# A change to a kernel

A Trainium2 kernel in Tile for eight cores. Each change is traced through the code before it is run; then its result is given, and at the end why.

## The inputs

From the reference program:

~~~python
D_MODEL = 1024
BATCH = 1
SEQ = 512
DEPTH = 2
CHUNK = 128
A_GROUPS = 4
A_GROUP_DIM = 128
A_WIDTH = A_GROUPS * A_GROUP_DIM
DIL_WINDOWS = (128, 512, 2048)
DIL_RATES = (1, 4, 16)
N_DIL = 3
B_HEADS = 8
B_HEAD_DIM = 64
B_WIDTH = B_HEADS * B_HEAD_DIM
ROPE_DIM = B_HEAD_DIM // 4
ROPE_THETA = 500000.0
C_WIDTH = 512
C_KERNEL = 31
D_WIDTH = 512
D_KERNEL = 3
D_FF = -(-8 * D_MODEL // (3 * 256)) * 256
EPS = 1e-6
NEG_INF = -1e30
AB_IN = 2 * A_WIDTH + 3 * N_DIL * B_HEADS * B_HEAD_DIM
AB_OUT = A_WIDTH + B_WIDTH
CD_IN = 2 * C_WIDTH + 3 * D_WIDTH
CD_OUT = C_WIDTH + D_WIDTH
N_AB = (DEPTH + 1) // 2
N_CD = DEPTH // 2
kernel_name = 'hybrid_gmlp_dilattn_conformer_shortconv'
_drawn_inputs = setup_float32
def setup_float32(seed: int = 0) -> dict:
    key = jax.random.key(0)
    ks = jax.random.split(key, 24)
    f32 = jnp.float32
    def nrm(k, shape, scale):
        return jax.random.normal(k, shape, f32) * scale
    def gain(k, shape):
        return 1.0 + 0.05 * jax.random.normal(k, shape, f32)
    return {
        'x': jax.random.normal(ks[0], (BATCH, SEQ, D_MODEL), f32),
        'ab_norm_g': gain(ks[1], (N_AB, D_MODEL)),
        'ab_w_in': nrm(ks[2], (N_AB, D_MODEL, AB_IN), D_MODEL ** -0.5),
        'sgu_norm_g': gain(ks[3], (N_AB, A_WIDTH)),
        'sgu_norm_b': nrm(ks[4], (N_AB, A_WIDTH), 0.02),
        'sgu_w': nrm(ks[5], (N_AB, A_GROUPS, CHUNK, CHUNK), 0.5 * CHUNK ** -0.5),
        'sgu_bias': gain(ks[6], (N_AB, A_GROUPS, CHUNK)),
        'q_norm_g': gain(ks[7], (N_AB, N_DIL, B_HEAD_DIM)),
        'k_norm_g': gain(ks[8], (N_AB, N_DIL, B_HEAD_DIM)),
        'ab_w_out': nrm(ks[9], (N_AB, AB_OUT, D_MODEL), AB_OUT ** -0.5),
        'cd_norm_g': gain(ks[10], (N_CD, D_MODEL)),
        'cd_w_in': nrm(ks[11], (N_CD, D_MODEL, CD_IN), D_MODEL ** -0.5),
        'conv_c_w': nrm(ks[12], (N_CD, C_KERNEL, C_WIDTH), C_KERNEL ** -0.5),
        'conv_c_b': nrm(ks[13], (N_CD, C_WIDTH), 0.02),
        'c_ln_g': gain(ks[14], (N_CD, C_WIDTH)),
        'c_ln_b': nrm(ks[15], (N_CD, C_WIDTH), 0.02),
        'conv_d_w': nrm(ks[16], (N_CD, D_KERNEL, D_WIDTH), D_KERNEL ** -0.5),
        'cd_w_out': nrm(ks[17], (N_CD, CD_OUT, D_MODEL), CD_OUT ** -0.5),
        'ffn_norm_g': gain(ks[18], (DEPTH, D_MODEL)),
        'ffn_w_gate': nrm(ks[19], (DEPTH, D_MODEL, D_FF), D_MODEL ** -0.5),
        'ffn_w_up': nrm(ks[20], (DEPTH, D_MODEL, D_FF), D_MODEL ** -0.5),
        'ffn_w_down': nrm(ks[21], (DEPTH, D_FF, D_MODEL), D_FF ** -0.5),
    }
def setup_float32(seed=0):
    import zlib
    import numpy as np
    out = dict(_drawn_inputs(seed))
    spreads = {}
    factors = {'sgu_norm_g': 5.646,
     'sgu_norm_b': 26.966,
     'q_norm_g': 8.0,
     'k_norm_g': 8.0,
     'conv_c_b': 4.637,
     'c_ln_g': 3.362,
     'c_ln_b': 8.0,
     'sgu_bias': 3.072}
    for name, (base, spread) in spreads.items():
        noise = np.random.default_rng([zlib.crc32(name.encode()), seed]).standard_normal(out[name].shape)
        drawn = base * np.exp(spread * noise) if base else spread * noise
        out[name] = __import__('jax').numpy.asarray(drawn.astype(out[name].dtype))
    for name, factor in factors.items():
        out[name] = (out[name] * factor).astype(out[name].dtype)
    return out
def setup_inputs():
    return {k: jnp.asarray(v).astype(jnp.bfloat16) for k, v in setup_float32(0).items()}
~~~

## The kernel

This version passes the check below. Parts that the changes do not touch are left out, as marked.

~~~python
import numpy as np
import ml_dtypes
import concourse.bass as bass
from concourse import mybir
BF = mybir.dt.bfloat16
F32 = mybir.dt.float32
I32 = mybir.dt.int32
AF = mybir.ActivationFunctionType
ALU = mybir.AluOpType
AX = mybir.AxisListType
A8 = ("core_a", "core_b", "hbm")
A4 = ("core_a", "core_b")
GROUPS = [list(range(8))]
EPS = 1e-6
NEG = -1e30
S = 512
H = 256
MT = [128, 128, 96]
MAGIC = float(0x5F3759DF)
def input_shard_spec():
    return {
        "sgu_norm_g": (None, A8),
# ... lines 23 to 38 left out
def _tables():
    ident = np.eye(128, dtype=np.float32)
    ones = np.ones((128, 128), np.float32)
    tri = (np.arange(128)[:, None] <= np.arange(128)[None, :]).astype(np.float32)
    p = np.arange(128)
    cs, b, i = p // 64, (p % 64) // 32, p % 32
    kj = np.arange(128)[None, :]
    cols = [ones, tri]
    for s in range(2):
        for pair in range(2):
            m = np.full((128, 256), NEG, np.float32)
            qb = (4 * i + 2 * pair + cs)[:, None]
            m[:, :128][(kj >= qb) & ((2 * s + b)[:, None] > 0)] = 0
            m[:, 128:][kj <= qb] = 0
            cols.append(m)
        nk = 64 * (s + 1)
        kk = np.arange(nk)[None, :]
        qi = (64 * s + p % 64)[:, None]
        cols.append(np.where(kk <= qi, 0, NEG))
        cols.append(np.where((kk <= qi) & ((kk - qi) % 4 == 0), 0, NEG))
    t2 = np.concatenate(cols, 1).astype(ml_dtypes.bfloat16)
    inv = 500000.0 ** (-np.arange(8, dtype=np.float32) * 2.0 / 16)
    ang = np.arange(S, dtype=np.float32)[:, None] * inv[None, :].astype(np.float32)
    c, sn = np.cos(ang), np.sin(ang)
    cs16 = np.concatenate([c, c, -sn, sn], 1).astype(np.float32)
    tf = cs16.reshape(4, 128, 32).transpose(1, 0, 2).reshape(128, 128)
    return ident.astype(ml_dtypes.bfloat16), t2, np.ascontiguousarray(tf)
def kernel(tc, ins, outs):
    nc = tc.nc
# ... lines 68 to 71 left out
    d2 = nc.inline_tensor(t2np, name="tab2")
    d3 = nc.inline_tensor(tfnp, name="tabf")
    from contextlib import ExitStack
    with ExitStack() as es:
        pool = es.enter_context(tc.sbuf_pool(name="sb", bufs=1))
        pp = es.enter_context(tc.psum_pool(name="pp", bufs=8))
        def T(name, shape, dt=BF, tag=None):
            return pool.tile(shape, dt, name=name, tag=tag or name)
        def TT(tag, shape, bufs, dt=BF):
            return pool.tile(shape, dt, name=tag, tag=tag, bufs=bufs)
        def PS(name, shape=(128, 512), dt=F32):
            return pp.tile(list(shape), dt, name=name, tag="ps")
        act, dve, pe, gp, sp = nc.scalar, nc.vector, nc.tensor, nc.gpsimd, nc.sync
        E = mybir.EngineType
# ... lines 86 to 88 left out
        w1 = T("w1", [128, 8, 11, 64])
# ... lines 90 to 92 left out
        def ld_w1g(g):
            sp.dma_start(out=w1[:, :, g, :], in_=src[:, :, g, bass.ds(pid * 64, 64)])
# ... lines 95 to 98 left out
        ident = T("ident", [128, 128])
# ... lines 100 to 109 left out
        gp.dma_start(out=vr[0:8], in_=ins["ab_norm_g"][0].rearrange("(k p) -> k p", p=128))
        for i in range(2):
            gp.dma_start(out=vr[8 + 2 * i : 9 + 2 * i], in_=qn_[i : i + 2].rearrange("a d -> (a d)").unsqueeze(0))
            gp.dma_start(out=vr[9 + 2 * i : 10 + 2 * i], in_=kn_[i : i + 2].rearrange("a d -> (a d)").unsqueeze(0))
        mh = T("mh", [128, 4], F32)
        gp.memset(mh[:], -0.5)
        gbc = T("gbc", [128, 2, 3, 64])
        gp.dma_start(out=gbc[:, 0].rearrange("p a d -> p (a d)"), in_=qn_.rearrange("a d -> (a d)").unsqueeze(0).to_broadcast([128, 192]))
        gp.dma_start(out=gbc[:, 1].rearrange("p a d -> p (a d)"), in_=kn_.rearrange("a d -> (a d)").unsqueeze(0).to_broadcast([128, 192]))
        tabf = T("tabf", [128, 4, 32], F32)
        gp.dma_start(out=tabf[:].rearrange("p a b -> p (a b)"), in_=d3[:, :])
        tab2 = T("tab2s", [128, 256 + 640 + 768])
        sp.dma_start(out=tab2[:], in_=d2[:, :])
        ones, tri = tab2[:, 0:128], tab2[:, 128:256]
        for g in (8, 9, 10):
            ld_w1g(g)
        sgw = T("sgw", [128, 128])
        sp.dma_start(out=sgw[:], in_=ins["sgu_w"][0, 0])
        lng = T("lng", [128, 64])
        sp.dma_start(out=lng[:], in_=ins["sgu_norm_g"][0:1, :].to_broadcast([128, 64]))
        lnb = T("lnb", [128, 64])
        sp.dma_start(out=lnb[:], in_=ins["sgu_norm_b"][0:1, :].to_broadcast([128, 64]))
        vb = T("vb", [41, 128])
        vb_loads = [
# ... lines 134 to 175 left out
        def hold(t):
            dve.memset(t, 0.0)
        def late_ffn0():
            hold(wo[0][0:1, 0, 0:1])
            hold(wo[0][64:65, 0, 0:1])
            hold(wg[0][0:1, 0, 0:1])
            ld_wo(0)
            ld_gu(0, 0)
            ld_gu(0, 1)
            ld_down(0)
# ... lines 186 to 194 left out
        def late_gu(i):
            t = (wg, wu)[i][1]
            hold(t[0:1, 0, 0:1])
            hold(t[0:1, 4, 0:1])
            ld_gu(1, i)
        def late_down():
            wd[1] = T("wd1", [128, 3, 1024], tag="w1")
            hold(wd[1][0:1, 0:3, 0:1])
            ld_down(1)
        s2 = ins["cd_w_in"][0].rearrange("(k p) (g c) -> p k g c", p=128, g=5)
        QA, QC = T("QA", [128, 512]), T("QC", [128, 512])
        kz = [T(f"kz{g}", [128, 512]) for g in range(3)]
        gp.memset(kz[0][64:128], 0.0)
        gp.memset(kz[1][0:64], 0.0)
        gp.memset(kz[2][64:128], 0.0)
        gp.memset(QC[64:128], 0.0)
        CC = T("CC", [128, 544])
        gp.memset(CC[:, 0:32], 0.0)
        EE = T("EE", [128, 514])
        gp.memset(EE[0:64, :], 0.0)
        gp.memset(EE[64:128, 0:2], 0.0)
        WC = T("WC", [128, 16, 64])
        WD = T("WD", [128, 3, 64])
        gp.memset(WC[64:128, 0], 0.0)
        gp.memset(WD[0:64], 0.0)
        shared = []
        recv = {}
        def R(name, shape, dt=BF):
            recv[name] = T(name, shape, dt)
            shared.append(recv[name][:])
        for s in range(2):
            R(f"r_st{s}", [128, 8, 4], F32)
            for nm in ("h0", "x1", "a0", "x2", "h1", "x3", "a1"):
                if nm != "a1" or s == 0:
                    R(f"r_{nm}{s}", [128, 8, H])
# ... lines 230 to 236 left out
        cc = es.enter_context(
            tc.collective(replica_groups=GROUPS, shared_outs=shared, sems=len(shared))
        )
        sems = dict(zip(recv, cc.sems))
        es.enter_context(tc.manual_schedule(engines={E.PE, E.Activation, E.DVE, E.Pool}))
        def bcast(name, in_ap, **kw):
            dst = recv[name]
            inc = cc.remote_dma_broadcast_einops(dst[:], in_ap, remote_sem=sems[name], **kw)
            cc.wait_inc(sems[name], inc, acquire=[dst[:]])
            return dst
        AG = dict(repeat="R p f -> S p R f")
# ... lines 248 to 262 left out
        ss = T("ss", [128, 4], F32)
        r0 = T("r0", [128, 4], F32)
        hT = [T(f"hT{s}", [128, 8, H]) for s in range(2)]
        g0 = T("g0", [128, 12], F32)
        gA = T("gA", [128, 2], F32)
        pt_, dx = {}, {}
        def gains():
# ... lines 270 to 275 left out
            dve.memset(gA[64:80, 0:1], 1.0)
        def xsq(n):
            scr = TT("xsq", [128, 1024], 2)
            if n % 2 == 0:
                act.activation(scr[:], xt[n][:], AF.Square, accum_out=ss[:, n : n + 1])
            else:
                dve.tensor_tensor_reduce(scr[:], xt[n][:], xt[n][:], 1.0, 0.0, ALU.mult, ALU.add, ss[:, n : n + 1])
        def xr(n):
            dve.tensor_scalar(ss[:, n : n + 1], ss[:, n : n + 1], 1.0 / 1024, EPS, op0=ALU.mult, op1=ALU.add)
            gp.tensor_tensor(r0[:, n : n + 1], ss[:, n : n + 1], mh[:, 0:1], op=ALU.pow)
            dx[n] = T(f"dx{n}", [128, 128])
            dve.tensor_scalar(dx[n][:], ident[:], r0[:, n : n + 1], None, op0=ALU.mult)
        def xtr(n):
            for j in range(2):
                pt = PS(f"pt{n}{j}", (128, 4, 128))
                pt_[n, j] = pt
                for k in range(4):
                    kk = 4 * j + k
                    pe.matmul(pt[:, k], xt[n][:, 128 * kk : 128 * kk + 128], dx[n][:], start=True, stop=True)
        def xevac(n):
            s, o = n // 2, 128 * (n % 2)
            for k in range(4):
                act.activation(hT[s][:, k, o : o + 128], pt_[n, 0][:, k], AF.Copy, scale=g0[:, k : k + 1])
            dve.tensor_tensor(
                hT[s][:, 4:8, o : o + 128], pt_[n, 1][:], g0[:, 4:8].unsqueeze(2).to_broadcast([128, 4, 128]), op=ALU.mult
            )
        gp6 = T("gp6", [128, 6, 16], F32)
        cg = T("cg", [128, 4, 6, 16], F32)
        sg = T("sg", [128, 4, 6, 16], F32)
        def rope_tables():
            for o, (w, a, c) in ((0, (0, 0, 2)), (2, (1, 0, 2)), (4, (0, 2, 1)), (5, (1, 2, 1))):
                dve.tensor_copy(gp6[:, o : o + c, :], gbc[:, w, a : a + c, 0:16])
            dve.tensor_tensor(
                cg[:],
                tabf[:, :, 0:16].unsqueeze(2).to_broadcast([128, 4, 6, 16]),
                gp6[:].unsqueeze(1).to_broadcast([128, 4, 6, 16]),
                op=ALU.mult,
            )
            for o in (0, 8):
                dve.tensor_tensor(
                    sg[:, :, :, o : o + 8],
                    tabf[:, :, 16 + o : 24 + o].unsqueeze(2).to_broadcast([128, 4, 6, 8]),
                    gp6[:, :, 8 - o : 16 - o].unsqueeze(1).to_broadcast([128, 4, 6, 8]),
                    op=ALU.mult,
                )
        pq = {}
        def qk(s):
            for b in range(2):
                pq[2 * s + b] = PS(f"pq{2 * s + b}", (128, 6, 64))
            for k in range(8):
                wv = w1[:, k, 2:8, :].rearrange("p (a b) c -> p a b c", a=2)
                for b in range(2):
                    l = hT[s][:, k, 128 * b : 128 * b + 128]
                    o = pq[2 * s + b]
                    pe.matmul(o[:, 0:4], l, wv[:, :, 0:2, :], start=(k == 0), stop=(k == 7), skip_group_check=True)
                    pe.matmul(o[:, 4:6], l, wv[:, :, 2, :], start=False, stop=(k == 7), skip_group_check=True)
        qss = T("qss", [128, 2, 12], F32)
        qrs = {}
        qn = {}
        def qk_sq(s):
            for b in range(2):
                n = 2 * s + b
                sq = TT("qsq", [128, 6, 64], 2, F32)
                act.activation(sq[:], pq[n][:], AF.Square)
                dve.tensor_reduce(qss[:, s, 6 * b : 6 * b + 6], sq[:], AX.X, ALU.add)
        def qk_rs(s):
            dve.tensor_scalar(qss[:, s], qss[:, s], 1.0 / 64, EPS, op0=ALU.mult, op1=ALU.add)
            qrs[s] = rsqrt(f"qrs{s}", qss[:, s])
        def qk_rope(n):
            s, b = n // 2, n % 2
            rs = qrs[s][:, 6 * b : 6 * b + 6]
            q = T(f"qn{n}", [128, 6, 64])
            qn[n] = q
            p = pq[n]
            t1 = TT("rt1", [128, 6, 16], 2, F32)
            t2 = TT("rt2", [128, 6, 16], 2, F32)
            dve.tensor_tensor(t1[:], p[:, :, 0:16], cg[:, n], op=ALU.mult)
            for o in (0, 8):
                dve.tensor_tensor(t2[:, :, o : o + 8], p[:, :, 8 - o : 16 - o], sg[:, n, :, o : o + 8], op=ALU.mult)
            dve.tensor_tensor(t1[:], t1[:], t2[:], op=ALU.add)
            dve.tensor_tensor(q[:, :, 16:64], p[:, :, 16:64], rs.unsqueeze(2).to_broadcast([128, 6, 48]), op=ALU.mult)
            dve.tensor_tensor(q[:, :, 0:16], t1[:], rs.unsqueeze(2).to_broadcast([128, 6, 16]), op=ALU.mult)
        def qk_T(s):
            pA = PS(f"ptqa{s}", (128, 2, H), BF)
            pB = PS(f"ptqb{s}", (128, 2, H), BF)
# ... lines 361 to 374 left out
        v0 = T("v0", [128, 4, 64])
        v12 = T("v12", [128, 4, 128])
        pu_ = {}
        def uv_mm(s):
            p = PS(f"puv{s}", (128, 2, 128))
            pu_[s] = p
            for b in range(2):
                for k in range(8):
                    pe.matmul(
                        p[:, b], hT[s][:, k, 128 * b : 128 * b + 128],
                        w1[:, k, 0:2, :].rearrange("p a b -> p (a b)"), start=(k == 0), stop=(k == 7),
                    )
        def uv_ev(s):
            act.activation(uv[:, 2 * s : 2 * s + 2, :], pu_[s][:], AF.Gelu)
        def v_mm(s):
            p0 = PS(f"pv0{s}", (128, 2, 64))
            for b in range(2):
                for k in range(8):
                    pe.matmul(p0[:, b], hT[s][:, k, 128 * b : 128 * b + 128], w1[:, k, 8, :], start=(k == 0), stop=(k == 7))
            p1 = PS(f"pv{s}", (128, 4, 128))
            r = slice(64 * s, 64 * s + 64)
            for c in range(4):
                for k in range(8):
                    pe.matmul(
                        p1[r, c], hT[s][:, k, c:H:4], w1[:, k, 9:11, :].rearrange("p a b -> p (a b)"),
                        start=(k == 0), stop=(k == 7), tile_position=(0, 64 * s),
                    )
            act.copy(v0[:, 2 * s : 2 * s + 2, :], p0[:])
            act.copy(v12[r], p1[r])
        st = T("st", [128, 2, 4], F32)
        vsq = T("vsq", [128, 64], F32)
        rst = {}
        wT = T("wT", [128, 128])
        xres = T("xres", [128, 512], F32)
        hid = T("hid", [128, 512])
        fv = T("fv", [128, 41], F32)
        def sgu_stats(s):
            dve.tensor_reduce(st[:, s, 0:2], uv[:, 2 * s : 2 * s + 2, 64:128], AX.X, ALU.add)
            dve.tensor_scalar(st[:, s, 0:2], st[:, s, 0:2], 1.0 / 512, None, op0=ALU.mult)
            for b in range(2):
                v = uv[:, 2 * s + b, 64:128]
                dve.tensor_tensor_reduce(vsq[:], v, v, 1.0 / 512, 0.0, ALU.mult, ALU.add, st[:, s, 2 + b : 3 + b])
            rst[s] = bcast(f"r_st{s}", st[:, s], **AG)
        def vectors():
            pvb = PS("pvb", (128, 41), BF)
            pe.transpose(pvb[:], vb[:], ident[0:41, 0:41])
            dve.tensor_copy(fv[:, 0:10], pvb[:, 0:10])
            dve.tensor_scalar(fv[:, 10:41], pvb[:, 10:41], 0.5, None, op0=ALU.mult)
        sgb = fv[:, 0:1]
        gv = fv[:, 1:4]
        cbias, clng, clnb = fv[0:64, 4:5], fv[0:64, 5:6], fv[0:64, 6:7]
        def sgu_w():
            pw = PS("pw", (128, 128), BF)
            pe.transpose(pw[:], sgw[:], ident[:])
            dve.tensor_tensor(wT[:], pw[:], tri, op=ALU.mult)
        def residual():
            px = PS("px", (128, 512), BF)
            for n in range(4):
                pe.transpose(px[:, 128 * n : 128 * n + 128], xs[:, n, :], ident[:])
            act.copy(xres[:], px[:])
        def moments(name, Sr, dt):
            t = T(name + "_mt", [128, 4], F32)
# ... lines 437 to 443 left out
        def sgu_mom(s):
            sgm[s] = moments(f"sg{s}", rst[s], F32)
        def sgu_mix(s):
            t, rv = sgm[s]
            vl = T(f"vl{s}", [128, 2, 64])
            for b in range(2):
                dve.tensor_scalar(
                    vl[:, b], uv[:, 2 * s + b, 64:128], t[:, b : b + 1], rv[:, b : b + 1], op0=ALU.subtract, op1=ALU.mult
                )
            dve.tensor_tensor(vl[:], vl[:], lng[:].unsqueeze(1).to_broadcast([128, 2, 64]), op=ALU.mult)
            dve.tensor_tensor(vl[:], vl[:], lnb[:].unsqueeze(1).to_broadcast([128, 2, 64]), op=ALU.add)
            vls[s] = vl
        vls = {}
        def sgu_mm(s):
            pm = PS(f"pm{s}", (128, 2, 64))
            pe.matmul(pm[:].rearrange("p a b -> p (a b)"), wT[:], vls[s][:].rearrange("p n c -> p (n c)"), start=True, stop=True)
            av[s] = T(f"av{s}", [128, 2, 64])
            dve.scalar_tensor_tensor(av[s][:], pm[:], sgb, uv[:, 2 * s : 2 * s + 2, 0:64], op0=ALU.add, op1=ALU.mult)
        def sgu_T(s):
            pa = PS(f"pa{s}", (64, H), BF)
            for b in range(2):
                pe.transpose(pa[:, 128 * b : 128 * b + 128], av[s][:, b], ident[:])
            act.copy(hid[0:64, H * s : H * s + H], pa[:])
# ... lines 467 to 473 left out
        def scores(s, pr):
            nk = 64 * (s + 1)
            W = 256 + 2 * nk
            mo_ = 256 + 640 * s
            ps = PS(f"sc{s}{pr}")
            ps_sc[s, pr] = ps
            kw = dict(skip_group_check=True)
            pe.matmul(ps[:, 0:256], ident[:], tab2[:, mo_ + 256 * pr : mo_ + 256 * pr + 256], start=True, stop=False, **kw)
            pe.matmul(ps[:, 256:W], ident[:], tab2[:, mo_ + 512 : mo_ + 512 + 2 * nk], start=False, stop=False, **kw)
            for cs in range(2):
                c = 2 * pr + cs
                for b in range(2):
                    n = 2 * s + b
                    lo = 128 * (n - 1) if n else 0
                    r = 64 * cs + 32 * b
                    pe.matmul(
                        ps[r : r + 32, (0 if n else 128) : 256], QA[:, 128 * n + c : 128 * n + 128 : 4],
                        kz[0][:, lo : 128 * n + 128], start=False, stop=False, tile_position=(0, r), **kw,
                    )
                r = 64 * cs
                qs = slice(H * s + c, H * s + H, 4)
                ks = slice(c, H * (s + 1), 4)
                pe.matmul(ps[r : r + 64, 256 : 256 + nk], QA[:, qs], kz[1][:, ks], start=False, stop=False, tile_position=(0, r), **kw)
                pe.matmul(ps[r : r + 64, 256 + nk : W], QC[:, qs], kz[2][:, ks], start=False, stop=(cs == 1), tile_position=(0, r), **kw)
        def softmax(s, pr):
            W = 256 + 128 * (s + 1)
            i = 2 * s + pr
            c = slice(i, i + 1)
            ps = ps_sc[s, pr]
            dve.tensor_reduce(mx[:, c], ps[:, 0:W], AX.X, ALU.max)
            dve.tensor_scalar(nm_[:, c], mx[:, c], -0.125, None, op0=ALU.mult)
            P = T(f"P{i}", [128, 512])
            act.activation(P[:, 0:W], ps[:, 0:W], AF.Exp, bias=nm_[:, c], scale=0.125, accum_out=sm[:, c])
            Pt[s, pr] = P
        def sm_diag(s, pr):
            i = 2 * s + pr
            c = slice(i, i + 1)
            dve.reciprocal(ri[:, c], sm[:, c])
            D = T(f"D{i}", [128, 128])
            dve.tensor_scalar(D[:], ident[:], ri[:, c], None, op0=ALU.mult)
            Dt[s, pr] = D
        def ptp(s, pr):
            nk = 64 * (s + 1)
            P, D = Pt[s, pr], Dt[s, pr]
            pt = PS(f"ptp{s}{pr}", (128, 4, 128))
            for j in range(2):
                pe.matmul(pt[:, j], P[:, 128 * j : 128 * j + 128], D[:], start=True, stop=True)
            for j in range(2):
                pe.matmul(pt[0:nk, 2 + j], P[:, 256 + nk * j : 256 + nk * j + nk], D[:], start=True, stop=True)
            dst = PTt[s][:, pr]
            cp = act.copy if pr == 0 else dve.tensor_copy
            if s:
                cp(dst, pt[:])
            else:
                cp(dst[:, 0:2], pt[:, 0:2])
                cp(dst[0:nk, 2:4], pt[0:nk, 2:4])
        def pv(s):
            nk = 64 * (s + 1)
            po = PS(f"po{s}")
            first = [True]
            def mm(o, l, r, last=False):
                pe.matmul(o, l, r, start=first[0], stop=last, skip_group_check=True, tile_position=(0, 64))
                first[0] = False
            P = PTt[s]
# ... lines 538 to 549 left out
            act.copy(hid[64:128, H * s : H * s + H], po[64:128, 0:H])
        def build_conv():
            for o, j0, c0 in ((0, 0, 10), (64, 1, 11)):
                nj = 16 - j0
                r = slice(o, o + 64)
                dve.tensor_tensor(
                    WC[r, j0:16],
                    ident[r, r].unsqueeze(1).to_broadcast([64, nj, 64]),
                    fv[r, c0 : c0 + 2 * nj - 1 : 2].unsqueeze(2).to_broadcast([64, nj, 64]),
                    op=ALU.mult,
                )
            r = slice(64, 128)
            dve.tensor_tensor(
                WD[r], ident[r, r].unsqueeze(1).to_broadcast([64, 3, 64]), fv[r, 7:10].unsqueeze(2).to_broadcast([64, 3, 64]), op=ALU.mult
            )
        x1 = T("x1", [128, 512], F32, tag="xt0")
        x2 = T("x2", [128, 512], F32, tag="xt1")
        x3 = T("x3", [128, 512], BF)
        X, Rb, HF, RV, HR = {}, {}, {}, {}, {}
        def seg(t, s):
            return t[:, H * s : H * s + H]
        def mix_out(li, s, xin, xout):
            ps = PS(f"mo{li}{s}", (128, H))
            for r in range(8):
                pe.matmul(ps[:], wo[li][:, r, :], HR[li, s][:, r, :], start=(r == 0), stop=(r == 7))
            dve.tensor_tensor(seg(xout, s), ps[:], seg(xin, s), op=ALU.add)
        sqs = {}
        def pub_a(j, s, x):
            sq = TT(f"xq{s}", [128, H], 1)
            act.activation(sq[:], seg(x, s), AF.Square)
            xg = TT(f"xg{s}", [128, H], 1)
            dve.tensor_scalar(xg[:], seg(x, s), gv[:, j : j + 1], None, op0=ALU.mult)
            X[j, s] = bcast(f"r_x{j + 1}{s}", xg[:], **AG)
            sqs[j, s] = sq
        def pub_s(j, s):
            sq = sqs[j, s]
            ps = PS(f"pst{j}{s}", (128, 2))
            for n in range(2):
                pe.matmul(ps[:, n : n + 1], sq[:, 128 * n : 128 * n + 128], ones[:, 0:1], start=True, stop=True)
            sl = T(f"sl{j}{s}", [128, 2], F32)
            dve.tensor_scalar(sl[:], ps[:], 1.0 / 1024, EPS / 8, op0=ALU.mult, op1=ALU.add)
            bcast(f"r_s{j + 1}{s}", sl[:], **AG)
        def pub_b(j, s):
            Sr = recv[f"r_s{j + 1}{s}"]
            m = T(f"ms{j}{s}", [128, 2], F32)
            dve.tensor_reduce(m[:], Sr[:].rearrange("p r n -> p n r"), AX.X, ALU.add)
            return rsq(f"rr{j}{s}", m[:], BF)
        def bc(name, r, M):
            ps = PS(f"pb{name}", (128, H))
            for n in range(2):
                pe.matmul(ps[0:M, 128 * n : 128 * n + 128], r[:, n : n + 1].to_broadcast([128, M]), ident[:], start=True, stop=True)
            return ps
        def pub_c(j, s, r):
            Rb[j, s] = TT(f"Rb{s}", [128, H], 1)
            ps = bc(f"rb{j}{s}", r, 128)
            act.copy(Rb[j, s][:], ps[:])
        up_ps = {}
        def up_mm(l, s, m, j):
            M = MT[m]
            if m == 0:
                HF[l, s] = TT(f"hf{s}", [128, 3, H], 1)
            pg, pu = PS(f"pg{l}{s}{m}", (128, H)), PS(f"pu{l}{s}{m}", (128, H))
            for w, p in ((wg[l], pg), (wu[l], pu)):
                for k in range(8):
                    pe.matmul(p[0:M], w[:, k, 128 * m : 128 * m + M], X[j, s][:, k, :], start=(k == 0), stop=(k == 7))
            up_ps[l, s, m] = pg, pu
        def up_ev(l, s, m, j):
            M = MT[m]
            pg, pu = up_ps[l, s, m]
            a = TT("fa", [128, H], 4)
            b = TT("fb", [128, H], 4)
            R_ = Rb[j, s]
            dve.tensor_tensor(a[0:M], pg[0:M], R_[0:M], op=ALU.mult)
            act.activation(a[0:M], a[0:M], AF.Silu)
            dve.tensor_tensor(b[0:M], pu[0:M], R_[0:M], op=ALU.mult)
            dve.tensor_tensor(HF[l, s][0:M, m], a[0:M], b[0:M], op=ALU.mult)
        def down(l, s, q=None):
# ... lines 627 to 633 left out
            def part(d, ms):
                if d not in pds:
                    pds[d] = PS(f"pd{nm}{d}", (128, n))
                for m in ms:
                    M = MT[m]
# ... lines 639 to 644 left out
            for d in range(8):
                part(d, (2,) if d < nf else (0, 1, 2))
                if d % 2 == 0:
                    act.copy(snd[:, d], pds[d][:])
                else:
                    dve.tensor_copy(snd[:, d], pds[d][:])
            RV[l, s, q] = bcast(f"r_a{nm}", snd[:], **A2A)
        def ffn_sum(s, xin, xout):
            ps = PS(f"fs{s}", (128, H))
            for r in range(8):
                pe.matmul(ps[:], ident[:], RV[0, s, None][:, r, :], start=(r == 0), stop=(r == 7))
            dve.tensor_tensor(seg(xout, s), ps[:], seg(xin, s), op=ALU.add)
        hid2 = T("hid2", [128, 512])
        gbt = T("gbt", [128, 512])
        ccv = T("ccv", [64, 512])
        cps, b2s = {}, {}
        def cd_mm(s):
            p1, p2 = (PS(f"c{i}{s}", (128, H)) for i in (1, 2))
            Xs = X[1, s]
            for p, c0 in ((p2, 2), (p1, 0)):
                for k in range(8):
                    pe.matmul(p[:], w2[:, k, c0 : c0 + 2, :].rearrange("p a b -> p (a b)"), Xs[:, k, :], start=(k == 0), stop=(k == 7))
            cps[s] = [p1, p2, None]
        def cd_mm2(s):
            p3 = PS(f"c3{s}", (128, H))
            for k in range(8):
                pe.matmul(p3[64:128], w2[:, k, 4, :], X[1, s][:, k, :], start=(k == 0), stop=(k == 7), tile_position=(0, 64))
            cps[s][2] = p3
        def cd_ev(s):
            t0, L = H * s, H
            p1, p2, _ = cps[s]
            R_ = Rb[1, s]
            b2 = T(f"b2{s}", [128, L])
            b2s[s] = b2
            dve.tensor_tensor(b2[:], p2[:], R_[:], op=ALU.mult)
            th = T(f"th{s}", [64, L])
            act.activation(th[:], b2[0:64], AF.Tanh, scale=0.5)
            dve.tensor_tensor(gbt[:, t0 : t0 + L], p1[:], R_[:], op=ALU.mult)
            for o, d in ((0, 30), (64, 31)):
                dve.scalar_tensor_tensor(
                    CC[o : o + 64, d + t0 : d + t0 + L], th[:], 1.0, gbt[0:64, t0 : t0 + L], op0=ALU.add, op1=ALU.mult
                )
        def cd_ev2(s):
            t0, L = H * s, H
            b3 = T(f"b3{s}", [128, L])
            dve.tensor_tensor(b3[64:128], cps[s][2][64:128], Rb[1, s][64:128], op=ALU.mult)
            dve.tensor_tensor(EE[64:128, 2 + t0 : 2 + t0 + L], b3[64:128], b2s[s][64:128], op=ALU.mult)
        def conv_d(s):
            t0, L = H * s, H
            pd_ = PS(f"pdc{s}", (128, H))
            for i in range(3):
                pe.matmul(pd_[64:128], WD[:, i], EE[:, i + t0 : i + t0 + L], start=(i == 0), stop=(i == 2), tile_position=(0, 64))
            dve.tensor_tensor(hid2[64:128, t0 : t0 + L], pd_[64:128], gbt[64:128, t0 : t0 + L], op=ALU.mult)
        def conv_c(s):
            t0, L = H * s, H
            pc = PS(f"pc{s}", (128, H))
            for i in range(16):
                o = 30 - 2 * i
                pe.matmul(pc[0:64], WC[:, 15 - i], CC[:, o + t0 : o + t0 + L], start=(i == 0), stop=(i == 15))
            c = ccv[:, t0 : t0 + L]
            act.activation(c, pc[0:64], AF.Identity, bias=cbias)
            sq = T(f"cq{s}", [64, L])
            act.activation(sq[:], pc[0:64], AF.Square, bias=cbias)
            return sq
        def conv_st(s, sq):
            t0 = H * s
            ps = PS(f"pcs{s}", (128, 4))
            for n in range(2):
                pe.matmul(ps[:, n : n + 1], ccv[:, t0 + 128 * n : t0 + 128 * n + 128], ones[0:64, 0:1], start=True, stop=True)
                pe.matmul(ps[:, 2 + n : 3 + n], sq[:, 128 * n : 128 * n + 128], ones[0:64, 0:1], start=True, stop=True)
            sl = T(f"csl{s}", [128, 4], F32)
            dve.tensor_scalar(sl[:], ps[:], 1.0 / 512, None, op0=ALU.mult)
            bcast(f"r_cs{s}", sl[:], **AG)
        def cd_ln_a(s):
            t, r = moments(f"ln{s}", recv[f"r_cs{s}"], BF)
            tb = T(f"lnb{s}", [128, 2])
            dve.tensor_copy(tb[:], t[:, 0:2])
            return tb, r
        def cd_ln_b(s, dm, dr):
            t0, L = H * s, H
            Mb = bc(f"lm{s}", dm, 64)
            Rs = bc(f"lr{s}", dr, 64)
            a = T(f"la{s}", [64, L])
            dve.tensor_tensor(a[:], ccv[:, t0 : t0 + L], Mb[0:64], op=ALU.subtract)
            dve.tensor_tensor(a[:], a[:], Rs[0:64], op=ALU.mult)
            act.activation(hid2[0:64, t0 : t0 + L], a[:], AF.Silu, scale=clng, bias=clnb)
            HR[1, s] = bcast(f"r_h1{s}", hid2[:, t0 : t0 + L], **AG)
        def final(s, q=None):
            nb = 2 if q is None else 1
            nm = f"{s}" if q is None else f"{s}{q}"
            t0 = H * s + 128 * (q or 0)
            ps = PS(f"fin{nm}", (128, nb, 128))
            for n in range(nb):
                t = t0 + 128 * n
                pe.matmul(ps[:, n], x3[:, t : t + 128], ident[:], start=True, stop=False)
                for r in range(8):
                    pe.matmul(ps[:, n], RV[1, s, q][:, r, 128 * n : 128 * n + 128], ident[:], start=False, stop=(r == 7))
            y = T(f"y{nm}", [128, nb, 128])
            act.copy(y[:], ps[:])
            return bcast(f"r_y{nm}", y[:], repeat="R p n d -> S p n R d")
        def store(eng, Y, t0, nb):
            eng.dma_start(
                out=out[0, t0 : t0 + 128 * nb, :].rearrange("(n p) d -> p n d", p=128),
                in_=Y[:].rearrange("p n r d -> p n (r d)"),
            )
        def fill(n):
            w = PS("warm")
            for _ in range(n):
                pe.matmul(w[:], zz[:, 0:128], zz[:], start=True, stop=True)
        fill(13)
        xsq(0)
        xsq(1)
        xr(0)
        xtr(0)
        gains()
        xsq(2)
        xr(1)
        fill(1)
        xtr(1)
        xsq(3)
        xevac(0)
        xr(2)
        xtr(2)
        xevac(1)
        xr(3)
        xtr(3)
        qk(0)
        xevac(2)
        xevac(3)
        rope_tables()
        qk_sq(0)
        qk(1)
        uv_mm(0)
        uv_mm(1)
        qk_rs(0)
        uv_ev(0)
        uv_ev(1)
        qk_rope(0)
        qk_rope(1)
        qk_T(0)
        sgu_stats(0)
        sgu_stats(1)
        late_ffn0()
        qk_sq(1)
        v_mm(0)
        scores(0, 0)
        scores(0, 1)
        sgu_mom(0)
        qk_rs(1)
        sgu_mix(0)
        qk_rope(2)
        softmax(0, 0)
        softmax(0, 1)
        sgu_w()
        vectors()
        v_mm(1)
        qk_rope(3)
        sm_diag(0, 0)
        sm_diag(0, 1)
        ptp(0, 0)
        ptp(0, 1)
        sgu_mm(0)
        qk_T(1)
        sgu_T(0)
        pv(0)
        HR[0, 0] = bcast("r_h00", seg(hid, 0), **AG)
        sgu_mom(1)
        scores(1, 0)
        scores(1, 1)
        softmax(1, 0)
        softmax(1, 1)
        sgu_mix(1)
        residual()
        sm_diag(1, 0)
        sm_diag(1, 1)
        sgu_mm(1)
        mix_out(0, 0, xres, x1)
        pub_a(0, 0, x1)
        ptp(1, 0)
        ptp(1, 1)
        sgu_T(1)
        pub_s(0, 0)
        pv(1)
        act.activation(za[:], za[:], AF.Silu)
        HR[0, 1] = bcast("r_h01", seg(hid, 1), **AG)
        up_mm(0, 0, 0, 0)
        dg = pub_b(0, 0)
# ... lines 832 to 844 left out
        dg = pub_b(0, 1)
        pub_c(0, 1, dg)
        up_ev(0, 1, 0, 0)
        build_conv()
        up_mm(0, 1, 1, 0)
        up_ev(0, 1, 1, 0)
        ffn_sum(0, x1, x2)
        pub_a(1, 0, x2)
        late_down()
        up_mm(0, 1, 2, 0)
        pub_s(1, 0)
        up_ev(0, 1, 2, 0)
        down(0, 1)
        late_gu(0)
        dg = pub_b(1, 0)
        cd_mm(0)
        pub_c(1, 0, dg)
        cd_ev(0)
        ffn_sum(1, x1, x2)
        pub_a(1, 1, x2)
        late_gu(1)
        cd_mm2(0)
        cd_ev2(0)
        pub_s(1, 1)
        sq0 = conv_c(0)
        conv_d(0)
        cd_mm(1)
        conv_st(0, sq0)
        dg = pub_b(1, 1)
        pub_c(1, 1, dg)
        cd_ev(1)
        cd_mm2(1)
        dd = cd_ln_a(0)
        cd_ln_b(0, *dd)
        cd_ev2(1)
        sq1 = conv_c(1)
        conv_d(1)
        conv_st(1, sq1)
        mix_out(1, 0, x2, x3)
        pub_a(2, 0, x3)
        dd = cd_ln_a(1)
        pub_s(2, 0)
        cd_ln_b(1, *dd)
        up_mm(1, 0, 0, 2)
        dg = pub_b(2, 0)
        pub_c(2, 0, dg)
        up_ev(1, 0, 0, 2)
        mix_out(1, 1, x2, x3)
        pub_a(2, 1, x3)
        up_mm(1, 0, 1, 2)
        pub_s(2, 1)
# ... lines 896 to 916 left out
~~~

## The check

Each version is built for the chip and then run in the instruction-level simulator with its race detector on. The run must end, and the outputs must be finite and agree with the reference within bounds. A version can fail by a data race, a semaphore race, a deadlock, NaN or inf, wrong values, a read of memory that it has not written, or a refusal by the build. The simulator fills memory that was never written with NaN and refuses most reads of bytes that still belong to an earlier tile. Tile gives a tile its slot at its first write; tiles of one tag take their slots in the order in which the code first writes them, while other ready work may be reordered; a deadlock over slots is found when the kernel is built.

## Change 1, to the kernel above

~~~diff
--- before.py
+++ after.py
@@ -204,19 +204,20 @@
         s2 = ins["cd_w_in"][0].rearrange("(k p) (g c) -> p k g c", p=128, g=5)
         QA, QC = T("QA", [128, 512]), T("QC", [128, 512])
         kz = [T(f"kz{g}", [128, 512]) for g in range(3)]
-        gp.memset(kz[0][64:128], 0.0)
-        gp.memset(kz[1][0:64], 0.0)
-        gp.memset(kz[2][64:128], 0.0)
-        gp.memset(QC[64:128], 0.0)
         CC = T("CC", [128, 544])
-        gp.memset(CC[:, 0:32], 0.0)
         EE = T("EE", [128, 514])
-        gp.memset(EE[0:64, :], 0.0)
-        gp.memset(EE[64:128, 0:2], 0.0)
         WC = T("WC", [128, 16, 64])
         WD = T("WD", [128, 3, 64])
-        gp.memset(WC[64:128, 0], 0.0)
-        gp.memset(WD[0:64], 0.0)
+        def zeros():
+            gp.memset(kz[0][64:128], 0.0)
+            gp.memset(kz[1][0:64], 0.0)
+            gp.memset(kz[2][64:128], 0.0)
+            gp.memset(QC[64:128], 0.0)
+            gp.memset(CC[:, 0:32], 0.0)
+            gp.memset(EE[0:64, :], 0.0)
+            gp.memset(EE[64:128, 0:2], 0.0)
+            gp.memset(WC[64:128, 0], 0.0)
+            gp.memset(WD[0:64], 0.0)
         shared = []
         recv = {}
         def R(name, shape, dt=BF):
@@ -280,11 +281,13 @@
                 act.activation(scr[:], xt[n][:], AF.Square, accum_out=ss[:, n : n + 1])
             else:
                 dve.tensor_tensor_reduce(scr[:], xt[n][:], xt[n][:], 1.0, 0.0, ALU.mult, ALU.add, ss[:, n : n + 1])
-        def xr(n):
-            dve.tensor_scalar(ss[:, n : n + 1], ss[:, n : n + 1], 1.0 / 1024, EPS, op0=ALU.mult, op1=ALU.add)
-            gp.tensor_tensor(r0[:, n : n + 1], ss[:, n : n + 1], mh[:, 0:1], op=ALU.pow)
-            dx[n] = T(f"dx{n}", [128, 128])
-            dve.tensor_scalar(dx[n][:], ident[:], r0[:, n : n + 1], None, op0=ALU.mult)
+        def xr(s):
+            c = slice(2 * s, 2 * s + 2)
+            dve.tensor_scalar(ss[:, c], ss[:, c], 1.0 / 1024, EPS, op0=ALU.mult, op1=ALU.add)
+            gp.tensor_tensor(r0[:, c], ss[:, c], mh[:, 0:2], op=ALU.pow)
+            for n in (2 * s, 2 * s + 1):
+                dx[n] = T(f"dx{n}", [128, 128])
+                dve.tensor_scalar(dx[n][:], ident[:], r0[:, n : n + 1], None, op0=ALU.mult)
         def xtr(n):
             for j in range(2):
                 pt = PS(f"pt{n}{j}", (128, 4, 128))
@@ -319,10 +322,11 @@
                     op=ALU.mult,
                 )
         pq = {}
-        def qk(s):
+        def qk(s, k0=0, k1=8):
             for b in range(2):
-                pq[2 * s + b] = PS(f"pq{2 * s + b}", (128, 6, 64))
-            for k in range(8):
+                if k0 == 0:
+                    pq[2 * s + b] = PS(f"pq{2 * s + b}", (128, 6, 64))
+            for k in range(k0, k1):
                 wv = w1[:, k, 2:8, :].rearrange("p (a b) c -> p a b c", a=2)
                 for b in range(2):
                     l = hT[s][:, k, 128 * b : 128 * b + 128]
@@ -335,6 +339,11 @@
         def qk_sq(s):
             for b in range(2):
                 n = 2 * s + b
+                if s:
+                    sq = TT("qsq1", [128, 64], 2)
+                    for i in range(6):
+                        act.activation(sq[:], pq[n][:, i], AF.Square, accum_out=qss[:, s, 6 * b + i : 6 * b + i + 1])
+                    continue
                 sq = TT("qsq", [128, 6, 64], 2, F32)
                 act.activation(sq[:], pq[n][:], AF.Square)
                 dve.tensor_reduce(qss[:, s, 6 * b : 6 * b + 6], sq[:], AX.X, ALU.add)
@@ -386,21 +395,28 @@
                     )
         def uv_ev(s):
             act.activation(uv[:, 2 * s : 2 * s + 2, :], pu_[s][:], AF.Gelu)
-        def v_mm(s):
-            p0 = PS(f"pv0{s}", (128, 2, 64))
-            for b in range(2):
+        def v0_mm():
+            for s in range(2):
+                p0 = PS(f"pv0{s}", (128, 2, 64))
+                for b in range(2):
+                    for k in range(8):
+                        pe.matmul(p0[:, b], hT[s][:, k, 128 * b : 128 * b + 128], w1[:, k, 8, :], start=(k == 0), stop=(k == 7))
+                act.copy(v0[:, 2 * s : 2 * s + 2, :], p0[:])
+        pv12 = []
+        def v12_mm(c0, c1):
+            if not pv12:
+                pv12.extend(PS(f"pv{s}", (128, 4, 128)) for s in range(2))
+            for c in range(c0, c1):
                 for k in range(8):
-                    pe.matmul(p0[:, b], hT[s][:, k, 128 * b : 128 * b + 128], w1[:, k, 8, :], start=(k == 0), stop=(k == 7))
-            p1 = PS(f"pv{s}", (128, 4, 128))
-            r = slice(64 * s, 64 * s + 64)
-            for c in range(4):
-                for k in range(8):
-                    pe.matmul(
-                        p1[r, c], hT[s][:, k, c:H:4], w1[:, k, 9:11, :].rearrange("p a b -> p (a b)"),
-                        start=(k == 0), stop=(k == 7), tile_position=(0, 64 * s),
-                    )
-            act.copy(v0[:, 2 * s : 2 * s + 2, :], p0[:])
-            act.copy(v12[r], p1[r])
+                    for s in range(2):
+                        pe.matmul(
+                            pv12[s][64 * s : 64 * s + 64, c], hT[s][:, k, c:H:4], w1[:, k, 9:11, :].rearrange("p a b -> p (a b)"),
+                            start=(k == 0), stop=(k == 7), tile_position=(0, 64 * s),
+                        )
+        def v12_ev():
+            for s in range(2):
+                r = slice(64 * s, 64 * s + 64)
+                act.copy(v12[r], pv12[s][r])
         st = T("st", [128, 2, 4], F32)
         vsq = T("vsq", [128, 64], F32)
         rst = {}
@@ -422,7 +438,7 @@
             dve.tensor_scalar(fv[:, 10:41], pvb[:, 10:41], 0.5, None, op0=ALU.mult)
         sgb = fv[:, 0:1]
         gv = fv[:, 1:4]
-        cbias, clng, clnb = fv[0:64, 4:5], fv[0:64, 5:6], fv[0:64, 6:7]
+        cbias, clng, clnb = fv[:, 4:5], fv[:, 5:6], fv[:, 6:7]
         def sgu_w():
             pw = PS("pw", (128, 128), BF)
             pe.transpose(pw[:], sgw[:], ident[:])
@@ -480,21 +496,24 @@
             kw = dict(skip_group_check=True)
             pe.matmul(ps[:, 0:256], ident[:], tab2[:, mo_ + 256 * pr : mo_ + 256 * pr + 256], start=True, stop=False, **kw)
             pe.matmul(ps[:, 256:W], ident[:], tab2[:, mo_ + 512 : mo_ + 512 + 2 * nk], start=False, stop=False, **kw)
-            for cs in range(2):
-                c = 2 * pr + cs
-                for b in range(2):
-                    n = 2 * s + b
-                    lo = 128 * (n - 1) if n else 0
+            for b in (1, 0):
+                n = 2 * s + b
+                lo = 128 * (n - 1) if n else 0
+                for cs in range(2):
+                    c = 2 * pr + cs
                     r = 64 * cs + 32 * b
                     pe.matmul(
                         ps[r : r + 32, (0 if n else 128) : 256], QA[:, 128 * n + c : 128 * n + 128 : 4],
                         kz[0][:, lo : 128 * n + 128], start=False, stop=False, tile_position=(0, r), **kw,
                     )
-                r = 64 * cs
-                qs = slice(H * s + c, H * s + H, 4)
-                ks = slice(c, H * (s + 1), 4)
-                pe.matmul(ps[r : r + 64, 256 : 256 + nk], QA[:, qs], kz[1][:, ks], start=False, stop=False, tile_position=(0, r), **kw)
-                pe.matmul(ps[r : r + 64, 256 + nk : W], QC[:, qs], kz[2][:, ks], start=False, stop=(cs == 1), tile_position=(0, r), **kw)
+            for g in range(2):
+                for cs in range(2):
+                    c = 2 * pr + cs
+                    r = 64 * cs
+                    pe.matmul(
+                        ps[r : r + 64, 256 + nk * g : 256 + nk * g + nk], (QA, QC)[g][:, H * s + c : H * s + H : 4],
+                        kz[1 + g][:, c : H * (s + 1) : 4], start=False, stop=(g == 1 and cs == 1), tile_position=(0, r), **kw,
+                    )
         def softmax(s, pr):
             W = 256 + 128 * (s + 1)
             i = 2 * s + pr
@@ -656,7 +675,6 @@
             dve.tensor_tensor(seg(xout, s), ps[:], seg(xin, s), op=ALU.add)
         hid2 = T("hid2", [128, 512])
         gbt = T("gbt", [128, 512])
-        ccv = T("ccv", [64, 512])
         cps, b2s = {}, {}
         def cd_mm(s):
             p1, p2 = (PS(f"c{i}{s}", (128, H)) for i in (1, 2))
@@ -671,15 +689,17 @@
                 pe.matmul(p3[64:128], w2[:, k, 4, :], X[1, s][:, k, :], start=(k == 0), stop=(k == 7), tile_position=(0, 64))
             cps[s][2] = p3
         def cd_ev(s):
+            b2 = T(f"b2{s}", [128, H])
+            b2s[s] = b2
+            dve.tensor_tensor(b2[:], cps[s][1][:], Rb[1, s][:], op=ALU.mult)
+            th = T(f"th{s}", [64, H])
+            ths[s] = th
+            act.activation(th[:], b2[0:64], AF.Tanh, scale=0.5)
+        ths = {}
+        def cd_ev1(s):
             t0, L = H * s, H
-            p1, p2, _ = cps[s]
-            R_ = Rb[1, s]
-            b2 = T(f"b2{s}", [128, L])
-            b2s[s] = b2
-            dve.tensor_tensor(b2[:], p2[:], R_[:], op=ALU.mult)
-            th = T(f"th{s}", [64, L])
-            act.activation(th[:], b2[0:64], AF.Tanh, scale=0.5)
-            dve.tensor_tensor(gbt[:, t0 : t0 + L], p1[:], R_[:], op=ALU.mult)
+            th = ths[s]
+            dve.tensor_tensor(seg(gbt, s), cps[s][0][:], Rb[1, s][:], op=ALU.mult)
             for o, d in ((0, 30), (64, 31)):
                 dve.scalar_tensor_tensor(
                     CC[o : o + 64, d + t0 : d + t0 + L], th[:], 1.0, gbt[0:64, t0 : t0 + L], op0=ALU.add, op1=ALU.mult
@@ -695,23 +715,28 @@
             for i in range(3):
                 pe.matmul(pd_[64:128], WD[:, i], EE[:, i + t0 : i + t0 + L], start=(i == 0), stop=(i == 2), tile_position=(0, 64))
             dve.tensor_tensor(hid2[64:128, t0 : t0 + L], pd_[64:128], gbt[64:128, t0 : t0 + L], op=ALU.mult)
+        ccv, pcs_ = {}, {}
         def conv_c(s):
-            t0, L = H * s, H
-            pc = PS(f"pc{s}", (128, H))
+            t0 = H * s
+            pc = PS(f"pc{s}", (128, 128))
             for i in range(16):
-                o = 30 - 2 * i
-                pe.matmul(pc[0:64], WC[:, 15 - i], CC[:, o + t0 : o + t0 + L], start=(i == 0), stop=(i == 15))
-            c = ccv[:, t0 : t0 + L]
-            act.activation(c, pc[0:64], AF.Identity, bias=cbias)
-            sq = T(f"cq{s}", [64, L])
-            act.activation(sq[:], pc[0:64], AF.Square, bias=cbias)
-            return sq
-        def conv_st(s, sq):
-            t0 = H * s
+                o = 30 - 2 * i + t0
+                for n in range(2):
+                    pe.matmul(
+                        pc[64 * n : 64 * n + 64], WC[:, 15 - i], CC[:, o + 128 * n : o + 128 * n + 128],
+                        start=(i == 0), stop=(i == 15), tile_position=(0, 64 * n),
+                    )
+            c = T(f"cc{s}", [128, 128])
+            sq = T(f"cq{s}", [128, 128])
+            act.activation(c[:], pc[:], AF.Identity, bias=cbias)
+            act.activation(sq[:], pc[:], AF.Square, bias=cbias)
+            ccv[s] = c, sq
+        def conv_st(s):
             ps = PS(f"pcs{s}", (128, 4))
-            for n in range(2):
-                pe.matmul(ps[:, n : n + 1], ccv[:, t0 + 128 * n : t0 + 128 * n + 128], ones[0:64, 0:1], start=True, stop=True)
-                pe.matmul(ps[:, 2 + n : 3 + n], sq[:, 128 * n : 128 * n + 128], ones[0:64, 0:1], start=True, stop=True)
+            for j in range(2):
+                for n in range(2):
+                    r = slice(64 * n, 64 * n + 64)
+                    pe.matmul(ps[:, 2 * j + n : 2 * j + n + 1], ccv[s][j][r, :], ones[r, 0:1], start=True, stop=True)
             sl = T(f"csl{s}", [128, 4], F32)
             dve.tensor_scalar(sl[:], ps[:], 1.0 / 512, None, op0=ALU.mult)
             bcast(f"r_cs{s}", sl[:], **AG)
@@ -721,14 +746,21 @@
             dve.tensor_copy(tb[:], t[:, 0:2])
             return tb, r
         def cd_ln_b(s, dm, dr):
-            t0, L = H * s, H
-            Mb = bc(f"lm{s}", dm, 64)
-            Rs = bc(f"lr{s}", dr, 64)
-            a = T(f"la{s}", [64, L])
-            dve.tensor_tensor(a[:], ccv[:, t0 : t0 + L], Mb[0:64], op=ALU.subtract)
-            dve.tensor_tensor(a[:], a[:], Rs[0:64], op=ALU.mult)
-            act.activation(hid2[0:64, t0 : t0 + L], a[:], AF.Silu, scale=clng, bias=clnb)
-            HR[1, s] = bcast(f"r_h1{s}", hid2[:, t0 : t0 + L], **AG)
+            ps = [PS(f"pl{i}{s}", (128, 128)) for i in range(2)]
+            for p, v in zip(ps, (dm, dr)):
+                for n in range(2):
+                    pe.matmul(
+                        p[64 * n : 64 * n + 64], v[:, n : n + 1].to_broadcast([128, 64]), ident[:],
+                        start=True, stop=True, tile_position=(0, 64 * n),
+                    )
+            a = T(f"la{s}", [128, 128])
+            dve.tensor_tensor(a[:], ccv[s][0][:], ps[0][:], op=ALU.subtract)
+            dve.tensor_tensor(a[:], a[:], ps[1][:], op=ALU.mult)
+            for n in range(2):
+                r = slice(64 * n, 64 * n + 64)
+                t = H * s + 128 * n
+                act.activation(hid2[0:64, t : t + 128], a[r], AF.Silu, scale=clng[r], bias=clnb[r])
+            HR[1, s] = bcast(f"r_h1{s}", seg(hid2, s), **AG)
         def final(s, q=None):
             nb = 2 if q is None else 1
             nm = f"{s}" if q is None else f"{s}{q}"
@@ -754,72 +786,74 @@
         fill(13)
         xsq(0)
         xsq(1)
+        xsq(2)
         xr(0)
         xtr(0)
+        xtr(1)
         gains()
-        xsq(2)
+        fill(4)
+        xevac(0)
+        xsq(3)
+        xevac(1)
         xr(1)
-        fill(1)
-        xtr(1)
-        xsq(3)
-        xevac(0)
-        xr(2)
+        zeros()
+        qk(0, 0, 4)
         xtr(2)
-        xevac(1)
-        xr(3)
         xtr(3)
-        qk(0)
+        qk(0, 4, 8)
+        rope_tables()
         xevac(2)
         xevac(3)
-        rope_tables()
         qk_sq(0)
         qk(1)
+        qk_rs(0)
         uv_mm(0)
         uv_mm(1)
-        qk_rs(0)
         uv_ev(0)
         uv_ev(1)
+        v0_mm()
         qk_rope(0)
         qk_rope(1)
+        v12_mm(0, 2)
         qk_T(0)
+        qk_sq(1)
+        v12_mm(2, 4)
         sgu_stats(0)
         sgu_stats(1)
         late_ffn0()
-        qk_sq(1)
-        v_mm(0)
+        v12_ev()
         scores(0, 0)
         scores(0, 1)
+        softmax(0, 0)
+        qk_rs(1)
+        softmax(0, 1)
         sgu_mom(0)
-        qk_rs(1)
-        sgu_mix(0)
-        qk_rope(2)
-        softmax(0, 0)
-        softmax(0, 1)
+        sm_diag(0, 0)
         sgu_w()
         vectors()
-        v_mm(1)
-        qk_rope(3)
-        sm_diag(0, 0)
+        qk_rope(2)
         sm_diag(0, 1)
         ptp(0, 0)
         ptp(0, 1)
+        sgu_mix(0)
         sgu_mm(0)
-        qk_T(1)
+        qk_rope(3)
+        pv(0)
         sgu_T(0)
-        pv(0)
         HR[0, 0] = bcast("r_h00", seg(hid, 0), **AG)
         sgu_mom(1)
+        qk_T(1)
+        residual()
         scores(1, 0)
         scores(1, 1)
         softmax(1, 0)
         softmax(1, 1)
         sgu_mix(1)
-        residual()
+        mix_out(0, 0, xres, x1)
+        pub_a(0, 0, x1)
         sm_diag(1, 0)
         sm_diag(1, 1)
         sgu_mm(1)
-        mix_out(0, 0, xres, x1)
-        pub_a(0, 0, x1)
         ptp(1, 0)
         ptp(1, 1)
         sgu_T(1)
@@ -845,7 +879,6 @@
         dg = pub_b(0, 1)
         pub_c(0, 1, dg)
         up_ev(0, 1, 0, 0)
-        build_conv()
         up_mm(0, 1, 1, 0)
         up_ev(0, 1, 1, 0)
         ffn_sum(0, x1, x2)
@@ -853,6 +886,7 @@
         late_down()
         up_mm(0, 1, 2, 0)
         pub_s(1, 0)
+        build_conv()
         up_ev(0, 1, 2, 0)
         down(0, 1)
         late_gu(0)
@@ -860,31 +894,37 @@
         cd_mm(0)
         pub_c(1, 0, dg)
         cd_ev(0)
+        cd_ev1(0)
         ffn_sum(1, x1, x2)
         pub_a(1, 1, x2)
         late_gu(1)
         cd_mm2(0)
         cd_ev2(0)
         pub_s(1, 1)
-        sq0 = conv_c(0)
+        conv_c(0)
         conv_d(0)
+        conv_st(0)
         cd_mm(1)
-        conv_st(0, sq0)
         dg = pub_b(1, 1)
         pub_c(1, 1, dg)
+        dd = cd_ln_a(0)
         cd_ev(1)
         cd_mm2(1)
-        dd = cd_ln_a(0)
+        fill(3)
         cd_ln_b(0, *dd)
+        cd_ev1(1)
         cd_ev2(1)
-        sq1 = conv_c(1)
+        conv_c(1)
         conv_d(1)
-        conv_st(1, sq1)
+        conv_st(1)
         mix_out(1, 0, x2, x3)
         pub_a(2, 0, x3)
         dd = cd_ln_a(1)
+        fill(4)
         pub_s(2, 0)
+        fill(3)
         cd_ln_b(1, *dd)
+        fill(3)
         up_mm(1, 0, 0, 2)
         dg = pub_b(2, 0)
         pub_c(2, 0, dg)
~~~

### Trace

1. The diff, in order.
 - The memsets of `kz`, `QC`, `CC`, `EE`, `WC`, `WD` move into `zeros()`, called after `xr(1)`.
 - `xr` works on column pairs of `ss`, `r0`, `mh`.
 - `qk` takes a k range.
 - `qk_sq(1)` sums squares into `qss` on ScalarE through `qsq1`.
 - `v_mm` splits into `v0_mm`, `v12_mm`, `v12_ev`; banks `pv0`, `pv1` fill together.
 - `cbias`, `clng`, `clnb` widen to 128 partitions.
 - `scores` reorders its matmuls.
 - `ccv` becomes a dict of [128,128] tiles; `cd_ev` splits off `cd_ev1`.
 - `conv_c`, `conv_st` and `cd_ln_b` put sequence half n on partitions 64n to 64n+63.
 - The call list is reordered, with `fill` calls added.

2. Are the zeros written before any reader? `zeros()` precedes `qk_T(0)`, the first call that fills Q and K tiles, and precedes `scores(0, 0)`. `CC`, `EE`, `WC`, `WD` are used only from `build_conv` and `cd_ev1` on. The names bind at the same place as before, so the closure finds them. Closed by the call position.

3. `xr(0)` reads `ss[:, 0:2]`, written by `xsq(0)` and `xsq(1)`; `xr(1)` reads `ss[:, 2:4]`, written by `xsq(2)` and `xsq(3)`, both called earlier. `mh[:, 0:2]` lies inside the `[128, 4]` memset. `dx[0]` to `dx[3]` exist before their `xtr`.

4. Does splitting `qk(0)` break accumulation? `pq0` and `pq1` are made only at `k0 == 0`. The k=0 matmul into `o[:, 0:4]` has `start=True`; the one into `o[:, 4:6]` finds cleared bits and overwrites. k=4 to 7 continue with `start=False`. `xtr(2)` and `xtr(3)` write other tiles, and so other banks. k=0..3 need the ScalarE half of `xevac`, k=4..7 the VectorE half, both issued. Sound.

5. PSUM slots, eight of one tag. At `xtr(3)`: pq0, pq1, pt20, pt21, pt30, pt31, six. `qk(1)` makes eight; `uv_mm` waits for `xevac(2)` and `xevac(3)`, which precede it on ScalarE and VectorE. After `v0_mm`: pq0–3, puv0, puv1, pv00, pv01, eight. `v12_mm` needs two, freed by `uv_ev`, `v0_mm`'s copies or `qk_rope(0)`, all issued earlier and independent of `v12_mm`. After `qk_T(0)`, pq2, pq3, pv0 and pv1 remain, then sc00 and sc01. Later pq3 stays until `qk_rope(3)`, with ample slots. No cycle appears.

6. `v12_mm`: for c=0, k=0, s=0 the output is `pv12[0][0:64, 0]`; s=1 gives `pv12[1][64:128, 0]`. They are separate banks. At c=1, `start=True` clears bits over a finished c=0 region, not its data. c=3, k=7 stops both. `v12_ev` copies the same rows.

7. `qk_sq(1)`: each i writes one column of `qss`, `6*b+i`, covering 0..11. `qk_rs(1)` reads them later. The output tile is bf16 scratch, the accumulator output float32. Fine.

8. `scores`: the two mask matmuls still come first and cover 0:W. Order of the adds is irrelevant to the set of columns; r = 64cs+32b gives 0, 32, 64, 96. For n=0 the key range 0:128 meets columns 128:256, 128 wide. All operands have K=128, so only column tiles differ.

9. Are `fv[64:128, 4:7]` filled with the bias and gains? `vectors()` transposes all 128 columns of `vb` and copies `pvb[:, 0:10]`, so the bytes are written. Whether the upper halves of rows 4 to 6 hold duplicates depends on the `vb_loads` lines, which are left out. The upper half of the `conv_c_w` rows is already used at `c0 = 11`, so duplication exists for those. This stays open and is not counted.

10. `conv_c`: i=0, s=0 gives o=30; n=0 reads `CC[:, 30:158]`, n=1 `CC[:, 158:286]`, column 285 being the last `o=0` row value written by `cd_ev1(0)` (30..285). i=15 gives o=0. For s=1, n=1, i=0: 414 to 542, inside 544. Outputs are partitions 0:64 and 64:128 of one bank with K=128: column tiles, whose disjoint partitions may share a bank.

11. `conv_st` on the new layout: `pe.matmul(ps[:, 2 * j + n : 2 * j + n + 1], ccv[s][j][r, :], ones[r, 0:1], start=True, stop=True)` with `r = slice(64 * n, 64 * n + 64)`. For j=0, n=0 the operands start at partition 0, K=64; for n=1 at partition 64, K=64. So the four matmuls alternate between row tiles 0 and 64. M is 128, so each writes all four quadrants of the single tile `ps`, columns 0, 1, 2, 3. Does anything order n=0 against n=1? Both are TensorE instructions back to back with no semaphore between them. The Trainium skill's PSUM page says different row tiles cannot access one PSUM bank at the same time, that software must synchronise them, and that the measured result is error 1004 at four or more columns and silently wrong sums at one or two. Its TensorE page says matmuls in distinct row groups run concurrently, starting about 4 ns apart. Queue order is thus not separation here. Previously both halves used `ones[0:64, 0:1]`, one row tile, so the hazard is new. It is met in `conv_st(0)` and again in `conv_st(1)`.

12. `cd_ln_b`: the broadcasts use K=128 and column tiles 0 and 64 in separate `pl0`, `pl1`. The subtract has one PSUM input. The activation reads `a[64:128]` with scale and bias at the same partitions and writes `hid2[0:64]`; each n covers 128 columns of `hid2`. No further hazard. `cd_ev1(1)` sits after `cd_ln_b(0)` and before `conv_c(1)`, its reader.

13. Weighing: slots, accumulation and zeroing close. The unseen `vb_loads` leaves a possible wrong value, which cannot be decided. The fault on the printed lines is the pair of row tiles writing one bank in `conv_st`, on every schedule, since program order on TensorE is fixed. The forecast is a PSUM bank conflict reported as a race at `conv_st(0)`; the remaining doubt is whether the detector treats this pair as unordered.

Verdict before the run: it fails with a data race (chance of passing: 33 in 100).

### Result

The version failed with a data race.

~~~text
concourse.bass_interp.WorkerRaceCondition: Worker process crashed during simulation: 1 (exit code 1), 2 (exit code 1), 3 (exit code 1), 4 (exit code 1), 5 (exit code 1), 6 (exit code 1), 7 (exit code 1), 8 (exit code 1)
Worker 1 raised bass_rust.PsumBankConflict: PSUM bank conflict (core 0): PE WRITE(pcs0_1353) and the earlier PE WRITE(pcs0_1353) both use PSUM bank 5, partitions 0-31, and nothing orders them: the earlier instruction is PE instruction #1198 and engine PE is only synchronized with PE instructions through #1190. PSUM collision: two Tensor Engine matmuls from different row tiles (stationary operands at SBUF partitions 0 and 64, tiling mode 64x128) write the same PSUM bank quadrant (partitions 0-127 and 0-127) without ordering. The PE array runs different row tiles of one tiling mode concurrently; [cut]
Prior Instruction I-1354 :  PE Matmult out=[dt.float32@pcs0_1353_set:[[4, 128], [1, 1]]] in=[dt.bfloat16@tab2s_146_set:[[1664, 64], [1, 1]], dt.bfloat16@cc0_1344_set:[[128, 64], [1, 128]]] start_tensor_calc=True stop_tensor_calc=True tile_size=(64, 128) tile_position=(0, 0) ldweights=False  layer=timed_kernel
Current Instruction I-1355 :  PE Matmult out=[dt.float32@pcs0_1353_set+1:[[4, 128], [1, 1]]] in=[dt.bfloat16@tab2s_146_set+106496:[[1664, 64], [1, 1]], dt.bfloat16@cc0_1344_set+8192:[[128, 64], [1, 128]]] start_tensor_calc=True stop_tensor_calc=True tile_size=(64, 128) tile_position=(64, 0) ldweights=False  layer=timed_kernel
Prior Instruction Traceback:
File "kernel.py", line 906, in kernel
conv_st(0)
File "kernel.py", line 739, in conv_st
pe.matmul(ps[:, 2 * j + n : 2 * j + n + 1], ccv[s][j][r, :], ones[r, 0:1], start=True, stop=True)
~~~

## Trying a fix

Step 11 found it: I-1354 and I-1355 are its n=0 and n=1 matmuls at j=0, columns 0 and 1 of `pcs0_1353`, bank 5, with operands at partitions 0 and 64. The message is cut after the explanation. Each row tile needs its own PSUM tile.

~~~diff
--- before.py
+++ after.py
@@ -733,11 +733,12 @@
             ccv[s] = c, sq
         def conv_st(s):
-            ps = PS(f"pcs{s}", (128, 4))
+            ps = [PS(f"pcs{s}{n}", (128, 2)) for n in range(2)]
             for j in range(2):
                 for n in range(2):
                     r = slice(64 * n, 64 * n + 64)
-                    pe.matmul(ps[:, 2 * j + n : 2 * j + n + 1], ccv[s][j][r, :], ones[r, 0:1], start=True, stop=True)
+                    pe.matmul(ps[n][:, j : j + 1], ccv[s][j][r, :], ones[r, 0:1], start=True, stop=True)
             sl = T(f"csl{s}", [128, 4], F32)
-            dve.tensor_scalar(sl[:], ps[:], 1.0 / 512, None, op0=ALU.mult)
+            for n in range(2):
+                dve.tensor_scalar(sl[:, n:4:2], ps[n][:], 1.0 / 512, None, op0=ALU.mult)
             bcast(f"r_cs{s}", sl[:], **AG)
         def cd_ln_a(s):
~~~

Two live PSUM tiles never share a bank, so rows 0 to 63 and rows 64 to 127 now write apart. Columns n and n + 2 of `sl` keep the old layout of sums and squares. One more of the eight slots is used, after the earlier products have their readers issued, so a deadlock is unlikely. The main doubt is step 9: the upper halves of `fv[:, 4:7]` rest on left-out loads, and wrong values could have been hidden. Chance of passing: 80 in 100.

The patched version passed the check.

The pass confirms that the row-tile pair in `conv_st` was the fault and that eight slots suffice; the patched version was not run on a chip. The patch cures it: each row tile writes its own bank, with no added wait between the row tiles. It keeps the layout with one sequence half on each 64 partitions and gives up one more PSUM slot and one more VectorE instruction per call. The forecast's doubt over the left-out loads did not show. No other printed place needs the same mend.

## Why change 1 failed

The deciding rule is the one on the Trainium skill's PSUM page: matmuls from different row tiles of one tiling mode may not write one bank and quadrant unordered, and queue order does not order them. Before the change, `ccv` had 64 partitions and both halves used `ones[0:64, 0:1]`, so all four matmuls shared one row tile.

A chip would be harmed too: that page reports silently wrong sums at one or two columns, and each matmul here writes one. This kernel on a chip: not run.

The trace in hindsight. Step 11 decided the case, and its steps hold: starts at 0 and 64, K=64, M=128, one tile `ps`.

Step 9 rested on the left-out `vb_loads`. The patched version keeps the widened `cbias`, `clng`, `clnb` and passes, so that doubt settles for the check. Step 13's doubt about the detector is settled: it treats the pair as unordered.

To carry over. When a layout change makes matmuls of one tiling mode contract over partition slices that start in different row tiles, check whether their outputs share a PSUM bank and quadrant; disjoint columns and queue order do not protect them.
